# A change to a kernel

A Trainium2 kernel in Tile. Each change is traced through the code before it is run; then its result is given, and at the end why.

## The inputs

From the reference program:

~~~python
D_MODEL = 1024
BATCH = 1
SEQ = 256
DEPTH = 2
D_MLSTM = D_MODEL
N_MLSTM_HEADS = 4
MLSTM_HEAD_DIM = D_MLSTM // N_MLSTM_HEADS
D_CONV = D_MODEL
N_CONV_GROUPS = 8
D_MIX = D_MLSTM + D_CONV
D_IN_PROJ = 2 * D_MLSTM + 2 * D_CONV
MLSTM_CONV_K = 4
CONFORMER_CONV_K = 31
CHUNK = 128
D_FF = 4 * D_MODEL
N_ADA = 6
EPS = 1e-6
DEPTH_2 = 1
MEM_LEN = 256
RMS_EPS = 1e-6
NEG_INF = -1e30
FORCE = 1e6
POOL_WINDOWS = (2, 4, 8, 16)
POOL_GROUPS = len(POOL_WINDOWS)
POOL_GROUP_DIM = D_MODEL // 8
POOL_WIDTH = POOL_GROUPS * POOL_GROUP_DIM
NSA_HEADS = 16
NSA_KV_HEADS = 4
NSA_GROUP = NSA_HEADS // NSA_KV_HEADS
HEAD_DIM = 64
NSA_WIDTH = NSA_HEADS * HEAD_DIM
KV_WIDTH = NSA_KV_HEADS * HEAD_DIM
CMP_LEN = 32
CMP_STRIDE = 16
SEL_BLOCK = 64
N_SELECT = 16
WINDOW = 512
NSA_Q_BLOCK = 64
X_HEADS = 4
X_HEAD_DIM = 128
X_WIDTH = X_HEADS * X_HEAD_DIM
N_BUCKETS = 32
MAX_DISTANCE = 128
PEER_HEADS = 8
N_KEYS = 128
N_EXPERTS = N_KEYS * N_KEYS
PEER_QDIM = 256
PEER_HALF = PEER_QDIM // 2
def setup_inputs(seed=0):
    out = dict(first_inputs(seed))
    for name, value in second_inputs(seed + 1).items():
        if name != "x":
            out[name + "_2"] = value
    return out
def setup_inputs(seed=0):
    import zlib
    import numpy as np
    out = dict(_drawn_inputs(seed))
    spreads = {}
    factors = {'b_conv_m': 5.224,
     'g_mh': 3.716,
     'b_dw': 3.966,
     'g_cn': 2.967,
     'b_cn': 8.0,
     'pe_k_2': 64.0,
     'g_mem_2': 8.0,
     'g_ffn_2': 5.874,
     'rel_bias_2': 3.061,
     'pool_scale_2': 3.895}
    for name, (base, spread) in spreads.items():
        noise = np.random.default_rng([zlib.crc32(name.encode()), seed]).standard_normal(out[name].shape)
        drawn = base * np.exp(spread * noise) if base else spread * noise
        out[name] = __import__('jax').numpy.asarray(drawn.astype(out[name].dtype))
    for name, factor in factors.items():
        out[name] = (out[name] * factor).astype(out[name].dtype)
    return out
~~~

## The kernel

This version passes the check below. Parts that the changes do not touch are left out, as marked.

~~~python
import math
from contextlib import ExitStack
import concourse.bass as bass
import concourse.tile as tile
from concourse import mybir
from concourse._compat import with_exitstack
F32 = mybir.dt.float32
F32R = mybir.dt.float32r
U32 = mybir.dt.uint32
AF = mybir.ActivationFunctionType
OP = mybir.AluOpType
PSUM = bass.MemoryType.PSUM
P = 128
T = 256
D = 1024
KC = 8
L1 = 2
N_B = 101
STORE = 72
EPS = 1e-6
COLS = {}
NCOL = 0
for _l in range(L1):
    for _n, _w in (("b_ada", 48), ("g_pre_mix", 8), ("g_post_mix", 8), ("g_pre_mlp", 8), ("g_post_mlp", 8),
                   ("b_conv_m", 8), ("g_mh", 8), ("b_dw", 8), ("g_cn", 8), ("b_cn", 8),
                   ("w_conv_m", 32), ("w_dw", 256), ("b_gi", 1), ("b_gf", 1)):
        COLS[_n, _l] = (NCOL, _w)
        NCOL += _w
for _n, _w in (("c", 8), ("g_mix_2", 8), ("pool_scale_2", 4), ("g_mem_2", 8), ("g_ffn_2", 8), ("g_final_2", 8)):
    COLS[_n] = (NCOL, _w)
    NCOL += _w
CONST = {}
NCONST = 0
for _n, _w in (("ident", 128), ("sel_i", 128), ("sel_f", 128), ("sel_b", 512), ("diag", 32), ("has", 1), ("rcnt", 64)):
    CONST[_n] = (NCONST, _w)
    NCONST += _w
class Stream:
    RAW, HI, LO = 4, 4, 3
    def __init__(self, nc, pool):
        self.nc, self.pool = nc, pool
        self.units = []
        self.n_dma = self.n_hi = self.n_lo = self.n_use = 0
        self.raw, self.hi, self.lo = {}, {}, {}
        self.sub = nc.vector
    def add(self, ap):
        self.units.append(ap)
    def pump(self):
        nc, n = self.nc, len(self.units)
        while True:
            moved = False
            while self.n_dma < n and self.n_dma < self.n_lo + self.RAW:
                t = self.pool.tile([P, KC, P], F32, name="wraw", tag="wraw", bufs=self.RAW)
                nc.sync.dma_start(t, self.units[self.n_dma])
                self.raw[self.n_dma] = t
                self.n_dma += 1
                moved = True
            i = self.n_hi
            if i < self.n_dma and i < self.n_use + self.HI:
                self.hi[i] = self.pool.tile([P, KC, P], F32R, name="whi", tag="whi", bufs=self.HI)
                nc.scalar.copy(self.hi[i], self.raw[i])
                self.n_hi += 1
                moved = True
            i = self.n_lo
            if i < self.n_hi and i < self.n_use + self.LO:
                self.lo[i] = self.pool.tile([P, KC, P], F32R, name="wlo", tag="wlo", bufs=self.LO)
                self.sub.tensor_tensor(out=self.lo[i], in0=self.raw.pop(i), in1=self.hi[i].bitcast(F32),
                                       op=OP.subtract)
                self.n_lo += 1
                moved = True
            if not moved:
                break
    def next(self):
        self.pump()
        i = self.n_use
        assert i < self.n_lo
        self.n_use += 1
        return self.hi.pop(i), self.lo.pop(i)
@with_exitstack
def build(ctx: ExitStack, tc: tile.TileContext, A, out, stop=None):
    nc = tc.nc
    ctx.enter_context(tc.manual_schedule())
    ADA = 3.0
    const = ctx.enter_context(tc.tile_pool(name="const", bufs=1))
    wp = ctx.enter_context(tc.tile_pool(name="wp", bufs=1))
    act = ctx.enter_context(tc.tile_pool(name="act", bufs=11))
    sm = ctx.enter_context(tc.tile_pool(name="sm", bufs=2))
    ps = ctx.enter_context(tc.tile_pool(name="ps", bufs=1, space=PSUM))
    dram = ctx.enter_context(tc.tile_pool(name="dram", bufs=1, space=bass.MemoryType.DRAM))
    b1_stack = ExitStack()
    b1 = b1_stack.enter_context(tc.tile_pool(name="b1", bufs=1))
    def big(name, shape=(P, KC, T), dt=F32):
        return act.tile(list(shape), dt, name=name, tag="act")
    def small(name, n=T, bufs=2):
        return sm.tile([P, n], F32, name=name, tag=name, bufs=bufs)
    def mm_bank():
        return ps.tile([P, 512], F32, name="mm", tag="mm", bufs=2)
    def aux_bank():
        return ps.tile([P, 512], F32, name="aux", tag="aux", bufs=2)
    def acc_bank():
        return ps.tile([P, 512], F32, name="acc", tag="acc", bufs=4)
    mm = nc.tensor.matmul
    sc = nc.scalar
    ve = nc.vector
    cols = const.tile([P, NCOL], F32, name="cols")
    nc.sync.dma_start(cols, A["cols"])
    def col(name, l=None, i=0, n=1):
        o, w = COLS[(name, l)] if l is not None else COLS[name]
        return cols[:, o + i:o + i + n]
    x = const.tile([P, KC, T], F32, name="x")
    nc.sync.dma_start(x, A["xT"])
    cst = const.tile([P, NCONST], F32, name="cst")
    nc.sync.dma_start(cst, A["cst"])
    def cc(name, i=0, n=None):
        o, w = CONST[name]
        return cst[:, o + i:o + i + (n or w)]
    ident = cc("ident")
    eps = const.tile([P, 1], F32, name="eps")
    nc.gpsimd.memset(eps, EPS)
    ones = {}
    for d in (1, 128, 256):
        ones[d] = const.tile([P, P], F32, name=f"ones{d}")
        nc.gpsimd.memset(ones[d], 1.0 / d)
    table = [None]
    def tab(name):
        if table[0] != name:
            sc.preload_act_table_set(name)
            table[0] = name
    LNEXP, SILU, EXP = "natural_log_exp_and_others", "silu_and_others", "exp_and_others"
    pending = []
    def flush():
        while pending:
            pending.pop(0)()
    def split_chunk(src, hi, lo):
        sc.copy(hi, src)
        pending.append(lambda: ve.tensor_tensor(out=lo, in0=src, in1=hi.bitcast(F32), op=OP.subtract))
    later = []
    def run_later():
        while later:
            later.pop(0)()
    bgq, fillq = [], []
    credit = [0.0]
    def bg(budget):
        credit[0] += budget
        while bgq and credit[0] > 0:
            try:
                credit[0] -= next(bgq[0]) or 1.0
            except StopIteration:
                bgq.pop(0)
        if not bgq:
            credit[0] = 0.0
    def fill(n):
        while n > 0 and fillq:
            try:
                next(fillq[0])
                n -= 1
            except StopIteration:
                fillq.pop(0)
    def finish(g):
        for _ in g:
            pass
    ws = Stream(nc, wp)
    def three(o, hi, lo, rhs, start, stop):
        xh, xl = rhs
        mm(o, hi, xh, start=start, stop=False)
        mm(o, hi, xl, start=False, stop=False)
        mm(o, lo, xh, start=False, stop=stop)
    def unit(rhs, o, start, stop):
        flush()
        hi, lo = ws.next()
        for k in range(KC):
            three(o, hi[:, k, :], lo[:, k, :], rhs[k], start and k == 0, stop and k == KC - 1)
            if k == 3:
                run_later()
    def unit_pair(rhs, outs):
        flush()
        w = [ws.next() for _ in outs]
        for k in range(KC):
            for o, (hi, lo) in zip(outs, w):
                three(o, hi[:, k, :], lo[:, k, :], rhs[k], k == 0, k == KC - 1)
            if k == 3:
                run_later()
    def pairs(hi, lo):
        return [(hi[:, k, :], lo[:, k, :]) for k in range(KC)]
    def sum_acc(o, sq, k):
        mm(o[:, :T], ones[1], sq, start=k == 0, stop=k == KC - 1)
    def rstd_of(o):
        r = small("rs_r")
        tab(LNEXP)
        sc.activation(r, o[:, :T], AF.Ln, bias=eps, scale=1.0 / D)
        sc.activation(r, r, AF.Exp, scale=-0.5)
        return r
    def sumsq(src):
        o = aux_bank()
        for k in range(KC):
            q = small("sq", bufs=2)
            sc.activation(q, src[:, k, :], AF.Square)
            sum_acc(o, q, k)
        return o
# ... lines 199 to 213 left out
    def premod(l, g, isc):
        s = b1.tile([P, KC], F32, name="premod", tag="premod", bufs=2)
        ve.scalar_tensor_tensor(out=s, in0=mods[l][:, isc * 8:isc * 8 + 8], scalar=1.0, in1=col(g, l, n=8),
                                op0=OP.add, op1=OP.mult)
        return s
    def gated(l, g, igt):
        s = b1.tile([P, KC], F32, name="gated", tag="gated", bufs=2)
        ve.tensor_tensor(out=s, in0=mods[l][:, igt * 8:igt * 8 + 8], in1=col(g, l, n=8), op=OP.mult)
        return s
    def evict_y(o, y, k, gcol, so):
        q = small("sq", bufs=2)
        sc.activation(q, o, AF.Square)
        sc.activation(y[:, k, :], o, AF.Identity, scale=gcol[:, k:k + 1])
        later.append(lambda: sum_acc(so, q, k))
    def residual(y, so):
        run_later()
        r = rstd_of(so)
        fill(2)
        o = aux_bank()
        for k in range(KC):
            t = small("ta", bufs=3)
# ... lines 235 to 243 left out
    csil = const.tile([P, KC], F32, name="csil")
    sc.activation(csil, col("c", n=8), AF.Silu)
    crep = const.tile([P, KC, 32], F32, name="crep")
    ve.tensor_copy(crep, csil[:, :, None].to_broadcast([P, KC, 32]))
    mods = [const.tile([P, 48], F32, name=f"mod{l}") for l in range(L1)]
    def ada(l, part, bank, ahead, eng):
        wt = {}
        def load(n):
            if n < 4:
                wt[n] = big("wada", (P, 2, D))
                eng.dma_start(wt[n], A["w_ada"][l, 2 * n * P:2 * (n + 1) * P, part * D:(part + 1) * D].rearrange(
                    "(a p) d -> p a d", a=2))
        for n in range(ahead):
            load(n)
        yield ADA
        o = bank()
        for n in range(4):
            w = wt.pop(n)
            for a in range(2):
                for g in range(4):
                    mm(o[32 * g:32 * g + 32, 0:T], crep[:, 2 * n + a, :], w[:, a, g * T:(g + 1) * T],
                       start=n == 0 and a == 0, stop=n == 3 and a == 1, tile_position=(0, 32 * g))
            load(n + ahead)
            yield ADA
        row = b1.tile([P, 512], F32, name="wide", tag="wide", bufs=3)
        sc.copy(row[:, 0:T], o[:, 0:T])
        yield 1.0
        tr = bank()
        for b in range(2):
            nc.tensor.transpose(tr[:, b * P:(b + 1) * P], row[:, b * P:(b + 1) * P], ident)
        m = mods[l][:, part * 8:(part + 1) * 8]
        src = tr[:, 0:T].rearrange("p (b g r) -> p g b r", b=2, g=4)[:, :, :, 0]
        ve.tensor_tensor(out=m.rearrange("p (g b) -> p g b", b=2), in0=src,
                         in1=col("b_ada", l, part * 8, 8).rearrange("p (g b) -> p g b", b=2), op=OP.add)
        yield 1.0
    rvd = dram.tile([16, 384], F32, name="rvd")
    def bias_rows():
        relx = b1.tile([33, 16], F32, name="relx")
        nc.gpsimd.memset(relx[32:33, :], -1e30)
        nc.sync.dma_start(relx[0:32, :], A["rel"])
        oh = b1.tile([P, 512], F32, name="wide", tag="wide", bufs=3)[0:33, 0:384]
        nc.sync.dma_start(oh, A["buckets"])
        o = aux_bank()
        mm(o[0:16, 0:384], relx, oh, start=True, stop=True)
        rv = b1.tile([P, 512], F32, name="wide", tag="wide", bufs=3)[0:16, 0:384]
        ve.tensor_copy(rv, o[0:16, 0:384])
        nc.gpsimd.dma_start(rvd, rv)
    memo = {}
    def memory_prep():
        mt = big("mem")
        nc.gpsimd.dma_start(mt, A["memT"])
        yield
        o = aux_bank()
        for k in range(KC):
            q = small("sq", bufs=2)
# ... lines 299 to 310 left out
            split_chunk(t, hi[:, k, :], lo[:, k, :])
            if k % 2:
                yield
        memo["h"] = pairs(hi, lo)
        memo["kv"] = big("mkv", (P, 2, 4, T))
        yield
    def memory_keys():
        for c in range(4):
            o = mm_bank()
            hi, lo = ws.next()
            for k in range(KC):
                three(o[:, :T], hi[:, k, :], lo[:, k, :], memo["h"][k], k == 0, k == KC - 1)
                if k % 2:
                    yield
            sc.copy(memo["kv"][:, 0, c, :], o[:, :T])
    def memory_values():
        outs = [mm_bank(), mm_bank()]
        for _ in token_major(memo["h"], outs, 4, 512):
            yield
        for s in range(2):
            sc.copy(memo["kv"][:, 1, 2 * s:2 * s + 2, :].rearrange("p a b -> p (a b)"), outs[s])
    def token_major(rhs, outs, n_units, n):
        per = 1024 // n
        for u in range(n_units):
            hi, lo = ws.next()
            h2 = hi.rearrange("p a b -> p (a b)")
            l2 = lo.rearrange("p a b -> p (a b)")
            for s in range(2):
                for i in range(per):
                    k = u * per + i
                    xh, xl = rhs[k][0][:, s * P:(s + 1) * P], rhs[k][1][:, s * P:(s + 1) * P]
                    wh, wl = h2[:, i * n:(i + 1) * n], l2[:, i * n:(i + 1) * n]
                    o = outs[s][:, 0:n]
                    mm(o, xh, wh, start=k == 0, stop=False)
                    mm(o, xh, wl, start=False, stop=False)
                    mm(o, xl, wh, start=False, stop=k == KC - 1)
                    if n == 512 or i % 2:
                        yield
    if stop is None or stop < 2:
        for l in range(L1 if stop is None else stop + 1):
            for u in range(54):
                ws.add(A["wA"][l, u])
            if l == 1 and stop is None:
                for u in range(4):
                    ws.add(A["wB"][u])
            for u in range(54, 118):
                ws.add(A["wA"][l, u])
    if stop is None or stop >= 2:
        for u in range(4 if stop is None else 0, N_B):
            ws.add(A["wB"][u])
        for j in range(STORE):
            ws.add(A["pu"][j])
        for j in range(P):
            if j + STORE < P:
                ws.add(A["pu"][j + STORE])
            ws.add(A["pv"][:, j, :].rearrange("i (c d) -> i c d", c=KC))
    apad = [b1.tile([P, 288], F32, name=f"apad{i}") for i in range(2)]
    xpad = [b1.tile([P, 3 + T], F32, name=f"xpad{i}") for i in range(3)]
    for t in apad + xpad:
        nc.gpsimd.memset(t, 0.0)
    cvd = [dram.tile([D, 288], F32, name=f"cvd{l}") for l in range(L1)]
    def layer(l, xo):
        h = modulated(x, xo, premod(l, "g_pre_mix", 1), mods[l][:, 0:8], l == 0)
        tab(SILU)
        wg = b1.tile([P, 24, 32], F32, name="wg", tag="wg", bufs=1)
        nc.gpsimd.dma_start(wg, A["wg"][l])
        if l == 0:
            bgq.extend(ada(0, n, acc_bank, 2, nc.gpsimd) for n in (2, 3, 4))
        else:
            bgq.extend(ada(1, n, acc_bank, 2, nc.gpsimd) for n in (2, 3, 4, 5))
        win = {}
        def conv_load(c):
            if c >= KC:
                return
            r = b1.tile([P, 4, 284], F32, name="cwin", tag="cwin", bufs=2)
            src = cvd[l][:, :]
            for j in range(4):
                nc.sync.dma_start(r[32 * j:32 * j + 32],
                                    bass.AP(tensor=src.tensor, offset=src.offset + c * P * 288 + j,
                                            ap=[[288, 32], [32 * 288, 4], [1, 284]]))
            t = b1.tile([P, 32, 32], F32, name="ctap", tag="ctap", bufs=2)
            nc.gpsimd.tensor_tensor(out=t, in0=col("w_dw", l, c * 32, 32)[:, :, None].to_broadcast([P, 32, 32]),
                                    in1=cc("diag")[:, None, :].to_broadcast([P, 32, 32]), op=OP.mult)
            win[c] = (r, t)
        def conv31(c):
            o = aux_bank()
            r, t = win.pop(c)
            for k in range(8):
                for g in range(4):
                    mm(o[32 * g:32 * g + 32, 0:T], t[:, g * 8 + k, :], r[:, g, 4 * k:4 * k + T], start=k == 0,
                       stop=k == 7, tile_position=(0, 32 * g))
                if k % 2:
                    yield
            conv_load(c + 2)
            sc.activation(cv[:, c, :], o[:, 0:T], AF.Identity, bias=col("b_dw", l, c), scale=0.5)
        def conv_norm(c2):
            mu = aux_bank()
            cp2 = cv[:, 2 * c2:2 * c2 + 2, :].rearrange("p a b -> p (a b)")
            mm(mu, ones[128], cp2, start=True, stop=True)
            ve.tensor_tensor(out=cp2, in0=cp2, in1=mu, op=OP.subtract)
            sq = b1.tile([P, 512], F32, name="wide", tag="wide", bufs=3)
            sc.activation(sq, cp2, AF.Square)
            yield
            mm(mu, ones[128], sq, start=True, stop=True)
            s2 = b1.tile([P, 512], F32, name="wide", tag="wide", bufs=3)
            tab(LNEXP)
            sc.activation(s2, mu, AF.Ln, bias=eps)
            sc.activation(s2, s2, AF.Exp, scale=-0.5)
            ve.tensor_tensor(out=cp2, in0=cp2, in1=s2, op=OP.mult)
            yield
        for c in range(KC):
            ob, oa = mm_bank(), mm_bank()
            if c == 0:
                unit_pair(h, [ob[:, :T], oa[:, :T]])
            else:
                unit(h, ob[:, :T], True, True)
            sg = small("sg")
            sc.activation(sg, ob[:, :T], AF.Tanh, scale=0.5)
            bg(1)
            if c:
                unit(h, oa[:, :T], True, True)
            ap = apad[c % 2]
            ve.scalar_tensor_tensor(out=ap[:, 30:286], in0=sg, scalar=1.0, in1=oa[:, :T], op0=OP.add, op1=OP.mult)
            nc.gpsimd.dma_start(cvd[l][c * P:(c + 1) * P, :], ap)
            bg(1)
        conv_load(0)
        conv_load(1)
        xms = {}
        xmh, xml = big("xm_h", dt=F32R), big("xm_l", dt=F32R)
        xch, xcl = big("xc_h", dt=F32R), big("xc_l", dt=F32R)
        def conv4(c):
            t = small("ta", bufs=3)
            xm = xms.pop(c)
            sc.activation(t, xm[:, 0:T], AF.Identity, scale=col("w_conv_m", l, c * 4), bias=col("b_conv_m", l, c))
            for k in range(1, 4):
                ve.scalar_tensor_tensor(out=t, in0=xm[:, k:k + T], scalar=col("w_conv_m", l, c * 4 + k), in1=t,
                                        op0=OP.mult, op1=OP.add)
            xc = small("tb", bufs=3)
            sc.activation(xc, t, AF.Silu)
            split_chunk(xc, xch[:, c, :], xcl[:, c, :])
        sz = big("sz")
        hg = b1.tile([P, KC], F32, name="hg", tag="hg", bufs=2)
        ve.tensor_scalar(hg, col("g_mh", l, n=8), 0.5, None, op0=OP.mult)
        for c in range(KC):
            o = mm_bank()
            unit(h, o[:, :T], True, True)
            xm = xms[c] = xpad[c % 3]
            sc.copy(xm[:, 3:], o[:, :T])
            split_chunk(xm[:, 3:], xmh[:, c, :], xml[:, c, :])
            if c:
                conv4(c - 1)
            bg(1)
            o = mm_bank()
            unit(h, o[:, :T], True, True)
            sc.activation(sz[:, c, :], o[:, :T], AF.Tanh, scale=0.5)
            sc.activation(sz[:, c, :], sz[:, c, :], AF.Identity, scale=hg[:, c:c + 1], bias=hg[:, c:c + 1])
            bg(1)
        conv4(KC - 1)
        bg(1000)
        cv = big("cv")
        for c in range(KC):
            bgq.append(conv31(c))
            if c % 2:
                bgq.append(conv_norm(c // 2))
        flush()
        v = big("v", (P, 2, 4, 256))
        vsum = b1.tile([P, 2, 4], F32, name="vsum", tag="vsum", bufs=1)
        for hp in range(2):
            hi, lo = ws.next()
            for j in range(2):
                hd = 2 * hp + j
                for s in range(2):
                    o = mm_bank()
                    for k in range(2):
                        xh = xmh[:, hd * 2 + k, s * P:(s + 1) * P]
                        xl = xml[:, hd * 2 + k, s * P:(s + 1) * P]
                        wi = (j * 2 + k) * 2
                        wh = hi[:, wi:wi + 2, :].rearrange("p a b -> p (a b)")
                        wl = lo[:, wi:wi + 2, :].rearrange("p a b -> p (a b)")
                        mm(o[:, :T], xh, wh, start=k == 0, stop=False)
                        mm(o[:, :T], xh, wl, start=False, stop=False)
                        mm(o[:, :T], xl, wh, start=False, stop=k == 1)
                    sc.activation(v[:, s, hd, :], o[:, :T], AF.Copy, accum_out=vsum[:, s, hd:hd + 1])
        vT = big("vT")
        def transpose_v(c2):
            o = aux_bank()
            for j in range(2):
                c = 2 * c2 + j
                for s in range(2):
                    nc.tensor.transpose(o[:, j * T + s * P:j * T + (s + 1) * P],
                                        v[:, s, c // 2, (c % 2) * P:(c % 2 + 1) * P], ident)
            ve.tensor_copy(vT[:, 2 * c2:2 * c2 + 2, :].rearrange("p a b -> p (a b)"), o)
        q, kk = big("q"), big("k")
        n = 0
        for dst in (q, kk):
            for hp in range(2):
                hi, lo = ws.next()
                for j in range(2):
                    hd = 2 * hp + j
                    for m in range(2):
                        o = mm_bank()
                        for k in range(2):
                            wi = (j * 2 + k) * 2 + m
                            three(o[:, :T], hi[:, wi, :], lo[:, wi, :],
                                  (xch[:, hd * 2 + k, :], xcl[:, hd * 2 + k, :]), k == 0, k == 1)
                        sc.copy(dst[:, hd * 2 + m, :], o[:, :T])
                transpose_v(n)
                n += 1
        go = aux_bank()
        for i in (4, 5, 2, 3, 0, 1):
            for g in range(4):
                n = i * 4 + g
                src = (q, kk, vT)[n // 8][:, n % 8, :]
                mm(go[32 * g:32 * g + 32, :T], wg[:, n, :], src, start=i == 4, stop=i == 1,
                   tile_position=(0, 32 * g))
        rows = big("rows")
        gsb = rows[:, 0, :]
        ve.tensor_copy(gsb, go[:, :T])
        bg(1)
        gp = aux_bank()
        mm(gp[:, 0:T], cc("sel_f"), gsb, start=True, stop=True)
        mm(gp[:, T:], cc("sel_i"), gsb, start=True, stop=True)
        fg, ig, ft = rows[:, 1, :], rows[:, 2, :], rows[:, 3, :]
        bcum, rr, mx, emt = rows[:, 4, :], rows[:, 5, :], rows[:, 6, :], rows[:, 7, :]
        tab(LNEXP)
        sc.activation(ft, gp[:, 0:T], AF.Abs, bias=col("b_gf", l))
        sc.activation(ft, ft, AF.Exp, scale=-1.0)
        sc.activation(ft, ft, AF.Ln, bias=1.0)
        ve.tensor_scalar(fg, gp[:, 0:T], col("b_gf", l), 0.0, op0=OP.add, op1=OP.min)
        ve.tensor_scalar(ig, gp[:, T:], col("b_gi", l), None, op0=OP.add)
        ss = []
        def scores(hd):
            so = acc_bank()
            ss.append(so)
            for k in range(2):
                kc = hd * 2 + k
                mm(so[:, 0:T], kk[:, kc, 0:P], q[:, kc, :], start=k == 0, stop=k == 1)
            for k in range(2):
                kc = hd * 2 + k
                mm(so[:, T:384], kk[:, kc, P:], q[:, kc, P:], start=k == 0, stop=k == 1)
# ... lines 551 to 556 left out
        bg(2)
        rT = aux_bank()
        for s in range(2):
            nc.tensor.transpose(rT[:, s * P:(s + 1) * P], rr[:, s * P:(s + 1) * P], ident)
        ve.tensor_tensor_scan(mx, one_row, rr, 0.0, op0=OP.mult, op1=OP.max)
        negm = b1.tile([P, 512], F32, name="wide", tag="wide", bufs=3)[:, 0:384]
        ve.tensor_scalar(negm[:, 0:T], mx, -1.0, None, op0=OP.mult)
        ve.tensor_scalar(negm[:, T:], mx[:, P:], -1.0, None, op0=OP.mult)
        rc = b1.tile([P, 2, 4], F32, name="rc", tag="rc", bufs=1)
        ve.tensor_copy(rc, rT[:, 0:T].rearrange("p (s h r) -> p s h r", s=2, h=4)[:, :, :, 0])
        ve.tensor_tensor(out=emt, in0=bcum, in1=mx, op=OP.add)
        nv = b1.tile([P, 2, 4], F32, name="nv", tag="nv", bufs=1)
# ... lines 569 to 571 left out
        def weights(hd):
            wb = mm_bank()
            mm(wb[:, 0:384], cc("sel_b", hd * P, P), negm, start=True, stop=True)
            w = b1.tile([P, 384], F32, name="mw", tag="mw", bufs=2)
            tab(LNEXP)
            sc.activation(w[:, 0:T], wb[:, 0:T], AF.Exp, bias=rc[:, 0, hd:hd + 1])
            sc.activation(w[:, T:], wb[:, T:384], AF.Exp, bias=rc[:, 1, hd:hd + 1])
            for o in (0, T):
                nc.gpsimd.affine_select(w[:, o:o + P], w[:, o:o + P], pattern=[[1, P]], compare_op=OP.is_ge,
                                        fill=0.0, base=0, channel_multiplier=-1)
            wts.append(w)
        weights(0)
        sc.activation(emt, emt, AF.Exp, scale=-1.0)
        den = aux_bank()
        nsb = big("nsb")
        for hd in range(4):
            for s in range(2):
                ve.tensor_scalar(v[:, s, hd, :], v[:, s, hd, :], nv[:, s, hd:hd + 1], None, op0=OP.add)
            sw = b1.tile([P, 384], F32, name="msw", tag="msw", bufs=2)
# ... lines 591 to 594 left out
            bg(1)
            no = acc_bank()
            for e in range(2):
                mm(no[:, e * T:(e + 1) * T], v[:, 0, hd, e * P:(e + 1) * P], sw[:, 0:T], start=True, stop=False)
                mm(no[:, e * T + P:(e + 1) * T], v[:, 1, hd, e * P:(e + 1) * P], sw[:, T:], start=False, stop=True)
            mm(den[32 * hd:32 * hd + 32, 0:T], ones[1][:, 0:32], sw[:, 0:T], start=True, stop=False,
               tile_position=(0, 32 * hd))
            mm(den[32 * hd:32 * hd + 32, P:T], ones[1][:, 0:32], sw[:, T:], start=False, stop=True,
               tile_position=(0, 32 * hd))
            sq = b1.tile([P, 512], F32, name="wide", tag="wide", bufs=3)
            sc.activation(sq, no, AF.Square)
            ve.tensor_tensor(out=nsb[:, 2 * hd:2 * hd + 2, :], in0=no.rearrange("p (a b) -> p a b", a=2),
                             in1=sz[:, 2 * hd:2 * hd + 2, :], op=OP.mult)
            for e in range(2):
                mm(den[32 * hd:32 * hd + 32, T:], ones[256][:, 0:32], sq[:, e * T:(e + 1) * T], start=e == 0,
                   stop=e == 1, tile_position=(0, 32 * hd))
        dd, vv = rows[:, 0, :], rows[:, 1, :]
        sc.activation(dd, den[:, 0:T], AF.Abs)
        ve.tensor_tensor(out=dd, in0=dd, in1=emt, op=OP.max)
        ve.scalar_tensor_tensor(out=dd, in0=dd, scalar=EPS, in1=dd, op0=OP.mult, op1=OP.mult)
        ve.tensor_tensor(out=vv, in0=den[:, T:], in1=dd, op=OP.add)
        ve.tensor_scalar(vv, vv, 1e18, None, op0=OP.min)
        tab(LNEXP)
        sc.activation(vv, vv, AF.Ln)
        sc.activation(vv, vv, AF.Exp, scale=-0.5)
        bg(4)
        hmh, hml = big("hm_h", dt=F32R), big("hm_l", dt=F32R)
        for hd in range(4):
            o = acc_bank()
            mm(o[:, 0:T], cc("sel_b", hd * P, P), vv, start=True, stop=True)
            for e in range(2):
                c = hd * 2 + e
                ve.tensor_tensor(out=nsb[:, c, :], in0=nsb[:, c, :], in1=o[:, 0:T], op=OP.mult)
                flush()
                split_chunk(nsb[:, c, :], hmh[:, c, :], hml[:, c, :])
            bg(1)
        bg(10000)
        ah, al = big("a_h", dt=F32R), big("a_l", dt=F32R)
        hm = pairs(hmh, hml)
        accs = [acc_bank() for _ in range(4)]
        yo = [accs[m // 2][:, (m % 2) * T:(m % 2 + 1) * T] for m in range(KC)]
        tab(SILU)
        if l == 1 and stop is None:
            bgq.append(memory_prep())
        for m in range(KC):
            unit(hm, yo[m], m % 2 == 0, False)
            sc.activation(cv[:, m, :], cv[:, m, :], AF.Silu, bias=col("b_cn", l, m), scale=col("g_cn", l, m))
            split_chunk(cv[:, m, :], ah[:, m, :], al[:, m, :])
            bg(1)
        if l == 0:
            fillq.append(ada(0, 5, mm_bank, 4, nc.gpsimd))
            fill(1)
        elif stop is None:
            fillq.append(memory_keys())
        gc = gated(l, "g_post_mix", 2)
        y = big("y")
        so = aux_bank()
        for m in range(KC):
            unit(pairs(ah, al), yo[m], False, m % 2 == 1)
            bg(1)
            if m % 2:
                evict_y(yo[m - 1], y, m - 1, gc, so)
                evict_y(yo[m], y, m, gc, so)
        bg(1000)
        xo = residual(y, so)
        h = modulated(x, xo, premod(l, "g_pre_mlp", 4), mods[l][:, 24:32])
        fill(1000)
        accs = [acc_bank() for _ in range(4)]
        yo = [accs[m // 2][:, (m % 2) * T:(m % 2 + 1) * T] for m in range(KC)]
        gc = gated(l, "g_post_mlp", 5)
        so = None
        if l == 0 and stop is None:
            bgq.append(ada(1, 0, aux_bank, 2, nc.gpsimd))
        def square(c, o, fh, fl):
            r = small("ta", bufs=3)
            sc.activation(r, o, AF.Relu)
            f = small("tb", bufs=3)
            sc.activation(f, r, AF.Square)
            split_chunk(f, fh[:, c, :], fl[:, c, :])
        for kg in range(4):
            fh, fl = big("f_h", dt=F32R), big("f_l", dt=F32R)
            for c in range(KC):
                if kg == 0 and c < 2:
                    if c == 0:
                        o2 = [mm_bank()[:, :T] for _ in range(2)]
                        unit_pair(h, o2)
                    square(c, o2[c], fh, fl)
                    continue
                o = mm_bank()
                unit(h, o[:, :T], True, True)
                square(c, o[:, :T], fh, fl)
                bg(1)
            if kg == 3:
                y = big("y")
                so = aux_bank()
                if l == 0:
                    fillq.append(ada(1, 1, mm_bank, 4, nc.gpsimd))
                    fill(1)
                elif stop is None:
                    fillq.append(memory_values())
            for m in range(KC):
                unit(pairs(fh, fl), yo[m], kg == 0 and m % 2 == 0, kg == 3 and m % 2 == 1)
                if kg == 3 and m % 2:
                    evict_y(yo[m - 1], y, m - 1, gc, so)
                    evict_y(yo[m], y, m, gc, so)
        return residual(y, so)
    bias_rows()
    if stop is None or stop < 2:
        parts = [ada(0, n, mm_bank, 4, nc.sync) for n in (1, 0)]
        for g in parts:
            next(g)
        xo = sumsq(x)
        for g in parts:
            finish(g)
        for l in range(L1):
            xo = layer(l, xo)
            fill(1000)
            if stop == l:
                break
    else:
        xo = sumsq(x)
    b1_stack.close()
    if stop is not None and stop < 2:
        nc.sync.dma_start(out, x)
        return
    if stop is not None:
        finish(memory_prep())
        flush()
        finish(memory_keys())
        finish(memory_values())
    wk_stack = ctx.enter_context(ExitStack())
    wk = wk_stack.enter_context(tc.tile_pool(name="wk", bufs=1))
    wcmp = big("wcmp", (P, 2, 16, 64))
    nc.sync.dma_start(wcmp, A["wcmp"])
    pe = wk.tile([P, 2, 16], F32, name="pe")
    nc.sync.dma_start(pe, A["pe"])
    wgrp = wk.tile([P, 4, P], F32, name="wgrp")
    nc.sync.dma_start(wgrp, A["wgrp"])
    src = rvd[:, :]
    tzs = []
    for g2 in range(2):
        tz = big("tz", (P, KC, T))
        nc.sync.dma_start(tz, bass.AP(tensor=src.tensor, offset=src.offset + g2 * 8 * 384,
                                      ap=[[1, P], [384, 8], [1, T]]))
        tzs.append(tz)
    kcz = wk.tile([P, 4, 32], F32, name="kcz")
    nc.gpsimd.memset(kcz, 0.0)
    vcx = wk.tile([P, 2, 4, 32], F32, name="vcx")
    nc.gpsimd.memset(vcx, 0.0)
    vcr = wk.tile([P, 4, 4, 64], F32, name="vcr")
    nc.gpsimd.memset(vcr, 0.0)
    tcm = wk.tile([P, 2, 16, 32], F32, name="tcm")
    nc.gpsimd.memset(tcm, -1e30)
    up = wk.tile([P, 16 + T], F32, name="up")
    nc.gpsimd.memset(up[:, 0:16], 0.0)
    mkv = memo["kv"]
    h = modulated(x, xo, col("g_mix_2", n=8), None)
    tab(EXP)
    kz = big("kz", (P, 4, 512))
    nc.gpsimd.memset(kz, 0.0)
    def tokens(i, outs):
        tok = wk.tile([P, 4, T], F32, name="tok", tag="st", bufs=2)
        for c in range(2):
            for hf in range(2):
                r = slice(64 * hf, 64 * hf + 64)
                sc.copy(tok[0:64, 2 * c + hf, :], outs[c][r, :T])
                ve.tensor_copy(tok[64:128, 2 * c + hf, 0:T - 1], outs[c][r, 1:T])
        blk = wk.tile([P, 16, 4, 15], F32, name="blk", tag="pt", bufs=2)
        for l2 in range(0, 16, 8):
            ve.tensor_tensor(out=blk[:, l2:l2 + 8],
# ... lines 765 to 767 left out
    def compress(i, blk):
        o = aux_bank()
        for l in range(16):
            for hf in range(2):
# ... lines 772 to 780 left out
    def spread_vc():
        tr = aux_bank()
        for gp in range(2):
            nc.tensor.transpose(tr[:, gp * P:(gp + 1) * P], vcx[:, gp].rearrange("p a b -> p (a b)"), ident)
        for r in range(4):
            b = slice(32 * r, 32 * r + 32)
            ve.tensor_copy(vcr[b, r].rearrange("p a b -> p (a b)"), tr[b, 0:T])
# ... lines 788 to 795 left out
    bgs = wk.tile([P, 2, 3, 16], F32, name="bgs")
# ... lines 797 to 800 left out
    def spread_gates():
        tr = aux_bank()
        for t in range(2):
            nc.tensor.transpose(tr[:, t * P:(t + 1) * P], bgT[:, t * P:(t + 1) * P], ident)
        ve.tensor_scalar(bgs.rearrange("p t b h -> p t (b h)"),
                         tr[:, 0:T].rearrange("p (t n) -> p t n", t=2)[:, :, 0:48], 1.0, 0.5, op0=OP.add,
                         op1=OP.mult)
        ve.tensor_scalar(bgs[:, 0, 0, :], bgs[:, 0, 0, :], cc("has"), None, op0=OP.mult)
# ... lines 809 to 822 left out
    pct = wk.tile([P, 4, T], F32, name="pct")
    def cmp_steps(g):
        gp = g // 2
        o = aux_bank()
        for r in range(4):
            mm(o[32 * r:32 * r + 32, 0:T], kcz[:, g, :], q[:, gp * 4 + r, :], start=True, stop=True,
# ... lines 829 to 831 left out
        yield
        tr = aux_bank()
        for t in range(2):
            nc.tensor.transpose(tr[:, t * P:(t + 1) * P], s[:, t * P:(t + 1) * P], ident)
        p = wk.tile([P, 2, 4, 32], F32, name="pc", tag="pc", bufs=2)
# ... lines 837 to 839 left out
        m = wk.tile([P, 2, 4], F32, name="cm", tag="cm", bufs=2)
# ... lines 841 to 849 left out
        yield
        tr = aux_bank()
        for t in range(2):
            nc.tensor.transpose(tr[:, t * P:(t + 1) * P], p[:, t].rearrange("p r c -> p (r c)"), ident)
        sc.copy(pct[:, g, :], tr[:, 0:T])
        yield
    def cmp_all():
        gens = [cmp_steps(g) for g in range(4)]
        for n in range(7):
            for g in range(3, -1, -1):
                if 0 <= n - g < 4:
                    next(gens[g])
            yield
    bgq.append(cmp_all())
    for c in range(4):
        o = mm_bank()
# ... lines 866 to 878 left out
    def cross():
# ... lines 880 to 883 left out
        def c1(t, h2):
            if h2 == 0:
                ps_[t] = (wk.tile([P, 4, T], F32, name="xp", tag="st", bufs=2),
                          wk.tile([P, 4], F32, name="xm4", tag="xm4", bufs=2),
                          wk.tile([P, 4], F32, name="xf4", tag="xf4", bufs=2))
            p, m, f = ps_[t]
            o = acc_bank()
            for j in range(2):
                hd = 2 * h2 + j
# ... lines 893 to 900 left out
        def c2(t):
            p, m, f = ps_[t]
            ve.reciprocal(f, f)
            for hd in range(4):
                ve.tensor_scalar(p[:, hd, :], p[:, hd, :], f[:, hd:hd + 1], None, op0=OP.mult)
        def c3(t, h2):
            p = ps_[t][0]
            tr = aux_bank()
            for j in range(2):
                for mb in range(2):
                    nc.tensor.transpose(tr[:, (j * 2 + mb) * P:(j * 2 + mb + 1) * P],
                                        p[:, 2 * h2 + j, mb * P:(mb + 1) * P], ident)
            sc.copy(pt[:, 2 * h2:2 * h2 + 2, :, t * P:(t + 1) * P].rearrange("p a b t -> p (a b) t"),
                    tr.rearrange("p (a t) -> p a t", a=4))
        def c4(hd):
            o = aux_bank()
            for mb in range(2):
                vv = mkv[:, 1].rearrange("p a b -> p (a b)")[:, mb * 512 + hd * P:mb * 512 + (hd + 1) * P]
                mm(o[:, 0:T], vv, pt[:, hd, mb, :], start=mb == 0, stop=mb == 1)
            split_chunk(o[:, 0:T], xo2[0][:, 0, hd, :], xo2[0][:, 1, hd, :])
# ... lines 921 to 936 left out
        for hd in range(0, 4, 2):
            c4(hd)
            c4(hd + 1)
            yield
    bgq.append(cross())
    vt = wk.tile([P, 2, 2, T], F32, name="vt")
    for br in range(2):
# ... lines 944 to 950 left out
    def att_scores(u):
# ... lines 952 to 954 left out
        st = wk.tile([P, 2, 2, ns], F32, name="st", tag="st", bufs=2)
        for i in range(2):
            hd = g * 4 + rp * 2 + i
            o = acc_bank()
            rhs = kz[:, g, :].rearrange("p (b s) -> p b s", b=2)[:, :, 0:ns]
            mm(o[:, 0:2 * ns], q[:, gp * 4 + rp * 2 + i, tch * P:(tch + 1) * P], rhs, start=True, stop=True)
# ... lines 961 to 964 left out
        m = wk.tile([P, 2, 2], F32, name="sm4", tag="sm4", bufs=3)
        m4 = m.rearrange("p i b -> p (i b)")
        ve.tensor_reduce(m4, s4, axis=mybir.AxisListType.X, op=OP.max, negate=True)
        f = wk.tile([P, 2, 2], F32, name="sf4", tag="sf4", bufs=3)
# ... lines 969 to 972 left out
    def att_scale(u, st, f):
        g, tch, rp = u
        s4 = st.rearrange("p i b s -> p (i b) s")
        f4 = f.rearrange("p i b -> p (i b)")
        ve.reciprocal(f4, f4)
        hd = g * 4 + rp * 2
        ve.tensor_tensor(out=f, in0=f, in1=bgs[:, tch, 1:3, hd:hd + 2].rearrange("p b h -> p h b"), op=OP.mult)
        for n in range(4):
            ve.tensor_scalar(s4[:, n, :], s4[:, n, :], f4[:, n:n + 1], None, op0=OP.mult)
    def att_transpose(u, st):
        g, tch, rp = u
        nb = 2 if tch else 1
        pt = wk.tile([P, 2 * nb, 2, P], F32, name="pt", tag="pt", bufs=2)
        for b2 in range(nb):
            tr = aux_bank()
            for j in range(2):
                br, sb = (b2, j) if nb == 2 else (j, 0)
# ... lines 990 to 995 left out
    def att_values(u, pt):
# ... lines 997 to 999 left out
        r = slice(64 * hf, 64 * hf + 64)
        o = acc_bank()
        for n in range(2 * nb):
            br, sb = (n // 2, n % 2) if nb == 2 else (n, 0)
# ... lines 1004 to 1011 left out
    def attention():
        onhl.extend((big("on_h", dt=F32R), big("on_l", dt=F32R)))
        us = [(g, tch, rp) for g in range(4) for rp in range(2) for tch in (1, 0)]
        n = len(us)
# ... lines 1016 to 1029 left out
    def pool_mix(g, pl):
        o = mm_bank()
        mm(o[:, :T], wgrp[:, g, :], pl, start=True, stop=True)
        t = small("tb", bufs=3)
        sc.activation(t, o[:, :T], AF.Copy, scale=col("pool_scale_2", i=g))
        split_chunk(t, plh[:, g, :], pll[:, g, :])
    for g in range(4):
# ... lines 1037 to 1042 left out
        while d < w:
            b = small("pa", 16 + T, bufs=2)
            ve.tensor_tensor(out=b[:, d:], in0=a[:, d:], in1=a[:, 0:16 + T - d], op=OP.add)
            nc.gpsimd.memset(b[:, 0:d], 0.0)
            a = b
            d *= 2
# ... lines 1049 to 1053 left out
        later.append(lambda g=g, pl=pl: pool_mix(g, pl))
        bg(2)
    bg(1000)
    bgq.append(attention())
    mg = big("mg")
    def merge(br, c, y):
# ... lines 1060 to 1074 left out
    def y_half(rh, rl, key):
        def f(o, c):
            if c % 2 == 0:
                half[key] = ws.next()
            hi, lo = half[key]
            for k in range(4):
                n = (c % 2) * 4 + k
                three(o, hi[:, n, :], lo[:, n, :], (rh[:, k, :], rl[:, k, :]), k == 0, k == 3)
        return f
# ... lines 1084 to 1092 left out
    for c in range(KC):
        merge(1, c, lambda o, c: unit(on, o, True, True))
        split_chunk(mg[:, c, :], mgh[:, c, :], mgl[:, c, :])
    xo = aux_bank()
    def project(c, o):
        ve.scalar_tensor_tensor(out=x[:, c, :], in0=o[:, :T], scalar=0.5, in1=x[:, c, :], op0=OP.mult, op1=OP.add)
        sq = small("sq", bufs=2)
        sc.activation(sq, x[:, c, :], AF.Square)
        later.append(lambda: sum_acc(xo, sq, c))
# ... lines 1102 to 1116 left out
    pp = ctx.enter_context(tc.tile_pool(name="pp", bufs=1))
# ... lines 1118 to 1120 left out
    iota = pp.tile([P, P], F32, name="iota")
    nc.gpsimd.iota(iota, pattern=[[1, P]], base=0, channel_multiplier=0, allow_small_or_imprecise_dtypes=True)
    sv = pp.tile([P, 2, 16, 16], F32, name="sv")
    iu = pp.tile([P, 2, 16, 16], U32, name="iu")
    icol, jcol, gcol = [pp.tile([P, T], F32, name=n) for n in ("icol", "jcol", "gcol")]
    def top16(src, val, idx):
        w = pp.tile([P, T], F32, name="tk", tag="tk", bufs=2)[:, 0:src.shape[-1]]
        ve.max(val[:, 0:8], src)
        ve.max_index(idx[:, 0:8], val[:, 0:8], src)
        ve.match_replace(w, val[:, 0:8], src, -3e38)
        ve.max(val[:, 8:16], w)
        ve.max_index(idx[:, 8:16], val[:, 8:16], w)
    def keys(grp, t, bank):
        for i in range(4):
            hp = grp * 4 + i
            top16(bank[:, i * P:(i + 1) * P], sv[:, t, hp, :], iu[:, t, hp, :])
            yield 1.7
    def route(t):
        X = mybir.AxisListType.X
        fi = pp.tile([P, 16, 16], F32, name="fi", tag="fi", bufs=1)
        ve.tensor_copy(fi, iu[:, t])
        cand = pp.tile([P, 8, 16, 16], F32, name="cand", tag="st8", bufs=2)
# ... lines 1143 to 1146 left out
        best = pp.tile([P, 8, 16], F32, name="best", tag="best", bufs=1)
        pos = pp.tile([P, 2, 8, 16], U32, name="pos", tag="pos", bufs=1)
# ... lines 1149 to 1154 left out
        pf = pp.tile([P, 2, 8, 16], F32, name="pf", tag="pf", bufs=1)
        ve.tensor_copy(pf, pos)
        top = pp.tile([P, 8], F32, name="top", tag="top", bufs=1)
# ... lines 1158 to 1160 left out
        sm8 = pp.tile([P, 8], F32, name="sm8", tag="sm8", bufs=1)
# ... lines 1162 to 1166 left out
        for s in range(2):
            eq = pp.tile([P, 8, 16, 16], F32, name="eq", tag="st8", bufs=2)
# ... lines 1169 to 1177 left out
            yield 2.4
        tr = aux_bank()
        for n, d in enumerate(dst):
            nc.tensor.transpose(tr[:, n * P:(n + 1) * P], d, ident)
# ... lines 1182 to 1184 left out
    NB = 4
    KBUD, UBUD, WCOST = 2.6, 2.6, 1.2
    wd = dram.tile([16, P, P * 16], F32, name="wd")
    def onehots(b):
        oa = pp.tile([P, NB, P], F32, name="oa", tag="oa", bufs=2)
        ob = pp.tile([P, NB, P], F32, name="ob", tag="ob", bufs=2)
        for i in range(NB):
            t = b * NB + i
            ve.tensor_scalar(oa[:, i, :], iota, icol[:, t:t + 1], None, op0=OP.is_equal)
            ve.tensor_scalar(ob[:, i, :], iota, jcol[:, t:t + 1], gcol[:, t:t + 1], op0=OP.is_equal, op1=OP.mult)
        return oa, ob
    wts = {}
    def load_w(jb):
        w = pp.tile([P, 16, 8, 16], F32, name="wt", tag="st8", bufs=2)
        nc.sync.dma_start(w.rearrange("p g j t -> p g (j t)"),
                          wd[:, :, jb * 128:(jb + 1) * 128].rearrange("g p n -> p g n"))
        wts[jb] = w
    def weights():
        nxt = onehots(0)
        stg = None
        for b in range(T // NB):
            oa, ob = nxt
            if b + 1 < T // NB:
                nxt = onehots(b + 1)
            o = aux_bank()
            for i in range(NB):
                mm(o[:, i * P:(i + 1) * P], oa[:, i, :], ob[:, i, :], start=True, stop=True)
            if b % 4 == 0:
                stg = pp.tile([P, P, 16], F32, name="stg", tag="st8", bufs=2)
# ... lines 1214 to 1217 left out
        load_w(0)
    ws.sub = nc.gpsimd
    gens = []
    for grp in range(4):
        while any(g.gi_frame is not None for g in gens[:max(0, 2 * grp - 2)]):
            bg(1)
        banks = [acc_bank(), acc_bank()]
        for i in range(4):
            hp = grp * 4 + i
# ... lines 1227 to 1230 left out
            def score(i=i, hp=hp, qc=qc, banks=banks):
                for t in range(2):
                    mm(banks[t][:, i * P:(i + 1) * P], qc[:, t * P:(t + 1) * P], sk[:, hp, :], start=True, stop=True)
            later.append(score)
            bg(KBUD)
        def select(grp=grp, banks=banks):
            for t in range(2):
                g = keys(grp, t, banks[t])
                gens.append(g)
                bgq.append(g)
        later.append(select)
    later.append(lambda: bgq.extend([route(0), route(1), weights()]))
    store = [big(f"store{i}") for i in range(STORE // 8)]
    def slot(j):
        j %= STORE
        return store[j // 8][:, j % 8, :]
    def u_unit(j):
        o = mm_bank()
        unit(h, o[:, :T], True, True)
        return o
# ... lines 1251 to 1256 left out
    def weighted(j):
        if j % 8 == 0 and j // 8 + 1 < 16:
            load_w(j // 8 + 1)
        w = wts[j // 8][:, :, j % 8, :]
        g = small("ta", bufs=3)
        ve.tensor_tensor(out=g.rearrange("p (a b) -> p a b", a=16), in0=slot(j).rearrange("p (a b) -> p a b", a=16),
                         in1=w, op=OP.mult)
        return g
    def split(g):
        gh = pp.tile([P, T], F32R, name="gh", tag="gh", bufs=2)
        gl = pp.tile([P, T], F32R, name="gl", tag="gl", bufs=2)
        split_chunk(g, gh, gl)
        flush()
        return gh, gl
    accs = [acc_bank() for _ in range(4)]
    yo = [accs[m // 2][:, (m % 2) * T:(m % 2 + 1) * T] for m in range(KC)]
    nxt = split(weighted(0))
    for j in range(P):
# ... lines 1275 to 1282 left out
        for c in range(KC):
            mm(yo[c], hi[:, c, :], gh, start=j == 0 and c % 2 == 0, stop=False)
            mm(yo[c], lo[:, c, :], gh, start=False, stop=False)
            mm(yo[c], hi[:, c, :], gl, start=False, stop=j == P - 1 and c % 2 == 1)
    xo = aux_bank()
    for c in range(KC):
        ve.tensor_tensor(out=x[:, c, :], in0=x[:, c, :], in1=yo[c], op=OP.add)
# ... lines 1290 to 1298 left out
def layout(inp):
    import numpy as np
    f = {k: np.asarray(v) for k, v in inp.items()}
    def colmat(v, w):
        return v.reshape(w, P).T
    def actT(v):
        return v.reshape(T, KC, P).transpose(2, 1, 0)
    cols = np.zeros((P, NCOL), np.float32)
    def put(name, l, a):
        o, w = COLS[(name, l)] if l is not None else COLS[name]
        cols[:, o:o + w] = a
    for l in range(L1):
        put("b_ada", l, colmat(f["b_ada"][l], 48))
        for n in ("g_pre_mix", "g_post_mix", "g_pre_mlp", "g_post_mlp", "b_conv_m", "g_mh", "b_dw", "g_cn", "b_cn"):
            put(n, l, colmat(f[n][l], 8))
        put("w_conv_m", l, f["w_conv_m"][l].reshape(4, 8, P).transpose(2, 1, 0).reshape(P, 32))
# ... lines 1315 to 1325 left out
    def putc(name, a):
        o, w = CONST[name]
        cst[:, o:o + w] = a
# ... lines 1329 to 1335 left out
    def tiles(w):
        K, M = w.shape
        return w.reshape(K // P, P, M // P, P).transpose(2, 1, 0, 3)
# ... lines 1339 to 1364 left out
    def kvc(i):
        return w2[:, o_kv + 256 * i:o_kv + 256 * (i + 1)]
    def rows(w, n):
        return w.reshape(w.shape[0] * n // 1024 // P, 1024 // n, P, n).transpose(0, 2, 1, 3).reshape(-1, P, KC, P)
    def halves(w):
        t = tiles(w)
        return t.reshape(4, 2, P, 4, P).transpose(0, 2, 1, 3, 4).reshape(4, P, KC, P)
# ... lines 1372 to 1407 left out
def kernel(**inputs):
# ... lines 1409 to 1413 left out
    aps = {n: nc.dram_tensor(n, a.shape, mybir.dt.from_np(a.dtype), kind="ExternalInput").ap()
           for n, a in arrays.items()}
    out = nc.dram_tensor("out", (P, KC, T), F32, kind="ExternalOutput").ap()
# ... lines 1417 to 1421 left out
~~~

## The check

Each version is built for the chip and then run in the instruction-level simulator with its race detector on. The run must end, and the outputs must be finite and agree with the reference within bounds. A version can fail by a data race, a semaphore race, a deadlock, NaN or inf, wrong values, a read of memory that it has not written, or a refusal by the build. The simulator fills memory that was never written with NaN and refuses most reads of bytes that still belong to an earlier tile. Tile gives a tile its slot at its first write; tiles of one tag take their slots in the order in which the code first writes them, while other ready work may be reordered; a deadlock over slots is found when the kernel is built. The race detector takes semaphore waits and drains, with what follows from them, as order. Queue order serves between TensorE's matmuls and transposes, except in the row-tile case below; on another engine it does not order a compute instruction's write after an earlier compute instruction's read, whatever the distance. It also counts as data races, when nothing orders them, two engines on one PSUM bank and 32-partition quadrant, reads included; two matmuls from different row tiles of one tiling mode into one bank and quadrant; and two Pool instructions in which different Q7 cores both read or both write the same 16 partitions, the cores being counted from each operand's start partition. A wait on an engine's compute instruction covers its earlier compute instructions. Most reads of SBUF or PSUM bytes last written under another tensor's name are refused, padding included.

## Change 1, to the kernel above

~~~diff
--- before.py
+++ after.py
@@ -79,7 +79,7 @@
 def build(ctx: ExitStack, tc: tile.TileContext, A, out, stop=None):
     nc = tc.nc
     ctx.enter_context(tc.manual_schedule())
-    ADA = 3.0
+    ADA = 2.8
     const = ctx.enter_context(tc.tile_pool(name="const", bufs=1))
     wp = ctx.enter_context(tc.tile_pool(name="wp", bufs=1))
     act = ctx.enter_context(tc.tile_pool(name="act", bufs=11))
@@ -375,9 +375,9 @@
         wg = b1.tile([P, 24, 32], F32, name="wg", tag="wg", bufs=1)
         nc.gpsimd.dma_start(wg, A["wg"][l])
         if l == 0:
-            bgq.extend(ada(0, n, acc_bank, 2, nc.gpsimd) for n in (2, 3, 4))
+            bgq.extend(ada(0, n, acc_bank, 2, nc.gpsimd) for n in (2, 3))
         else:
-            bgq.extend(ada(1, n, acc_bank, 2, nc.gpsimd) for n in (2, 3, 4, 5))
+            bgq.append(ada(1, 4, acc_bank, 2, nc.gpsimd))
         win = {}
         def conv_load(c):
             if c >= KC:
@@ -438,13 +438,15 @@
         xms = {}
         xmh, xml = big("xm_h", dt=F32R), big("xm_l", dt=F32R)
         xch, xcl = big("xc_h", dt=F32R), big("xc_l", dt=F32R)
-        def conv4(c):
+        def taps(c):
             t = small("ta", bufs=3)
             xm = xms.pop(c)
             sc.activation(t, xm[:, 0:T], AF.Identity, scale=col("w_conv_m", l, c * 4), bias=col("b_conv_m", l, c))
             for k in range(1, 4):
                 ve.scalar_tensor_tensor(out=t, in0=xm[:, k:k + T], scalar=col("w_conv_m", l, c * 4 + k), in1=t,
                                         op0=OP.mult, op1=OP.add)
+            return t
+        def conv4(c, t):
             xc = small("tb", bufs=3)
             sc.activation(xc, t, AF.Silu)
             split_chunk(xc, xch[:, c, :], xcl[:, c, :])
@@ -457,21 +459,23 @@
             xm = xms[c] = xpad[c % 3]
             sc.copy(xm[:, 3:], o[:, :T])
             split_chunk(xm[:, 3:], xmh[:, c, :], xml[:, c, :])
+            bg(1)
             if c:
-                conv4(c - 1)
-            bg(1)
+                conv4(c - 1, t)
             o = mm_bank()
             unit(h, o[:, :T], True, True)
             sc.activation(sz[:, c, :], o[:, :T], AF.Tanh, scale=0.5)
             sc.activation(sz[:, c, :], sz[:, c, :], AF.Identity, scale=hg[:, c:c + 1], bias=hg[:, c:c + 1])
+            t = taps(c)
             bg(1)
-        conv4(KC - 1)
-        bg(1000)
+        conv4(KC - 1, t)
         cv = big("cv")
         for c in range(KC):
             bgq.append(conv31(c))
             if c % 2:
                 bgq.append(conv_norm(c // 2))
+        if l == 0:
+            bgq.append(ada(0, 4, acc_bank, 2, nc.gpsimd))
         flush()
         v = big("v", (P, 2, 4, 256))
         vsum = b1.tile([P, 2, 4], F32, name="vsum", tag="vsum", bufs=1)
@@ -661,10 +665,11 @@
         fill(1000)
         accs = [acc_bank() for _ in range(4)]
         yo = [accs[m // 2][:, (m % 2) * T:(m % 2 + 1) * T] for m in range(KC)]
-        gc = gated(l, "g_post_mlp", 5)
         so = None
         if l == 0 and stop is None:
-            bgq.append(ada(1, 0, aux_bank, 2, nc.gpsimd))
+            bgq.extend(ada(1, n, aux_bank, 2, nc.gpsimd) for n in (0, 2, 3))
+        elif l == 1:
+            bgq.append(ada(1, 5, aux_bank, 2, nc.gpsimd))
         def square(c, o, fh, fl):
             r = small("ta", bufs=3)
             sc.activation(r, o, AF.Relu)
@@ -685,6 +690,8 @@
                 square(c, o[:, :T], fh, fl)
                 bg(1)
             if kg == 3:
+                bg(1000)
+                gc = gated(l, "g_post_mlp", 5)
                 y = big("y")
                 so = aux_bank()
                 if l == 0:
@@ -694,6 +701,7 @@
                     fillq.append(memory_values())
             for m in range(KC):
                 unit(pairs(fh, fl), yo[m], kg == 0 and m % 2 == 0, kg == 3 and m % 2 == 1)
+                bg(1)
                 if kg == 3 and m % 2:
                     evict_y(yo[m - 1], y, m - 1, gc, so)
                     evict_y(yo[m], y, m, gc, so)
~~~

### Trace

1. The diff, hunk by hunk.
 - `ADA = 2.8`: the credit an `ada` step costs, so where its instructions fall in the trace.
 - Layer start: l=0 queues parts 2, 3 (was 2, 3, 4) and l=1 queues part 4 (was 2 to 5). Tags `act`, `acc`, `wide`, and `mods`.
 - `conv4` is split into `taps(c)` (tag `ta`, `xpad`) and `conv4(c, t)` (tag `tb`, `xch`/`xcl`).
 - The loop is reordered and `bg(1000)` after it is removed.
 - `ada(0, 4, acc_bank, ...)` is queued behind `conv31`/`conv_norm` for l=0.
 - MLP: parts 0, 2, 3 of layer 1 (l=0) or part 5 (l=1) are queued on `aux_bank`; `gated(l, "g_post_mlp", 5)` moves to kg=3 behind a new `bg(1000)`; a `bg(1)` is added in each m trip.

2. Does removing `bg(1000)` leave an `ada` half emitted? One `ada` yields `ADA` once after the first loads, four times in its n loop, then 1.0 twice: 5 × 2.8 + 2 = 16. Layer 0 queues two, so 32. The first c loop gives 8 × 2 = 16 and the second 8 × 2 = 16, so 32 as well, exactly equal. `while bgq and credit[0] > 0` keeps stepping while credit is positive. The last step costs 1.0, and if it is still to come at the 32nd call, credit before it is about 1, far above rounding error, so it is taken. That last step contains the write of `m`. At worst a finished generator stays at the head and is popped by `StopIteration` at no cost. Credit then stands at 0 or a rounding error from it. Layer 1 queues only 16. Closed: every instruction of those parts is emitted before `cv`.

3. Is each `mods` part written before it is read?
 - Layer 0: parts 1, 0 are finished before the loop over l; 2 and 3 by step 2. Part 4 is drained by `bg(10000)` before `ah`, ahead of `premod(l, "g_pre_mlp", 4)`. Part 5 comes from `fillq` and `fill(1000)` before the MLP, ahead of the moved `gated`.
 - Layer 1: parts 0, 2, 3 cost 48. The credit given before kg=3's drain is 6+8+8+8 from the c loops and 24 from the m loops, 54; `bg(1000)` empties the queue in any case. Part 1 is in `fillq`, drained by `fill(1000)` after `layer(0)`. Part 4 is done in layer 1's first loop, of cost 16 against 16 or more. Part 5 is, at the latest, drained by the `bg(1000)` directly above `gc = gated(l, "g_post_mlp", 5)`.
 All reads have an earlier writer in the trace, so Tile records the dependency.

4. Can `ada(0, 4, acc_bank)` take an `acc` slot while the four `ss` banks are held? If it did in the head loop, `no` for head 0 would need a bank whose reader, the later product for head 1, stands behind DVE work that reads `no`. That would be a cycle, so the credit has to be counted. Ahead of part 4 stand eight `conv31` with four yields each, 32, and four `conv_norm` with two each, 8: 40 in all. Printed credit through the head loop is 1 + 2 + 4 = 7; `bg(4)` and four more `bg(1)` bring 15. Lines 551 to 556, 569 to 571 and 591 to 594 are left out and are not guessed at; they would have to add more than 30 credits to reach it. On the printed lines part 4 runs only inside `bg(10000)`.

5. State at `bg(10000)`. All `ss` and `no` banks have their last readers emitted, and each `o[:, 0:T]` of the `sel_b` loop has been read by its two multiplies. The one pending closure is the subtract for `nsb` chunk 7, which touches SBUF only. Hence `o` and `tr` of part 4 get `acc` slots, and `accs` asks for four only afterwards, when `tr` has been read by the add into `m`. In tag `act`, live tiles are `cv`, `nsb`, `hm_h`, `hm_l`: four, plus two or three `wada`, under 11. `wide` has three slots; `negm` and the head-loop `sq` tiles are finished by then, and `row` is one.

6. The taps reorder. Trip 0: `t` is not read since `if c:` is false; `taps(0)` binds it after `unit`. Trip 1: `conv4(0, t)` reads it, then `taps(1)` takes a new `ta`. Trip 7: `conv4(6, t)`, then `taps(7)`, and `conv4(KC - 1, t)` closes the loop. One `ta` tile is live at a time against three slots, and `ada` uses none. `xpad[c % 3]` is read by `taps(c)` in the same trip, before `xpad` of trip c+3 is rewritten; the split's subtract is flushed in the `unit` that follows. The zeroed columns 0 to 2 stay untouched.

7. Is a pending subtract lost or late? `conv4(c - 1, t)` appends after the split of `xm`; the next `unit` calls `flush()` and issues both. For chunk 7 the explicit `flush()` before `v` issues it, ahead of every matmul on `xcl`. The `Silu` calls still run under `tab(SILU)`, since `conv_norm`, which changes the table, enters the queue later.

8. Do `aux` banks suffice in the MLP? The printed MLP lines before kg=3 allocate no `aux`; the previous residual and modulation have already returned. Generators run one after another, each with `o` and then `tr`, on two slots. `so` is taken after `bg(1000)`, when `tr` of the last has been read. In kg=3's m trips `bgq` is empty, so the added `bg(1)` only resets credit and cannot interleave with `evict_y`.

9. PSUM accumulation: the new `bg(1)` places `ada` matmuls between `unit` calls that accumulate into `yo`. The Trainium skill's PSUM page says a first matmul clears written bits over its own 2 KiB bank and the quadrants it writes. `yo` lies in `acc` banks and `ada` in `aux` banks, so partial sums survive. The four column tiles of `ada` are in separate quadrants, each opened with its own start.

10. `act` slots in layer 1's MLP, the tightest new place: `h` 2, memory `hi`/`lo` 2, `mkv` 1, `f_h`/`f_l` 2, `wada` 2 to 3: nine or ten of 11. In kg 0 the credit is 6 + 8 = 14, which equals the five 2.8 steps, so the `wada` readers are emitted around the end of kg 0. Even a remainder into kg 1 meets dead kg 0 `f` tiles. In layer 0 the memory tiles are absent, and `ada(1, 1, mm_bank, 4, ...)` with its four loads starts after the drain. No allocation waits on a reader traced later.

11. `gc` moved: the only printed reads of the MLP's `gc` are the `evict_y` calls under kg=3, after the assignment. Tag `gated` has two slots and the post-mix column is finished. The new operands are existing tiles on the same engines.

12. Weighing: no fault is found. The riskiest new access is part 4's `acc_bank` behind the convolution generators; it is closed by the count of 40 against 15 and by `bg(10000)` standing before `accs`. The left-out lines of the layer carry the residual doubt, as a deadlock. The forecast is a pass.

Verdict before the run: it passes the check (chance of passing: 88 in 100).

### Result

The version passed the check.

## Why change 1 passed

A near version read memory that it had not written, or went out of bounds:

~~~text
RuntimeError: Attempt to read data for sbuf tensor mod1_97 (id: 16) accessed memory that's uninitialized
~~~

From that version to this one:

~~~diff
--- before.py
+++ after.py
@@ -666,5 +666,4 @@
         accs = [acc_bank() for _ in range(4)]
         yo = [accs[m // 2][:, (m % 2) * T:(m % 2 + 1) * T] for m in range(KC)]
-        gc = gated(l, "g_post_mlp", 5)
         so = None
         if l == 0 and stop is None:
@@ -693,4 +692,5 @@
             if kg == 3:
                 bg(1000)
+                gc = gated(l, "g_post_mlp", 5)
                 y = big("y")
                 so = aux_bank()
~~~

The likeliest break is the layer-1 gate. `gated` reads `mods[l][:, igt * 8:igt * 8 + 8]`, here columns 40 to 47 of `mod1`, and in layer 1 only `ada(1, 5, aux_bank, 2, nc.gpsimd)` writes them. The change moves that generator from the start of the layer to the MLP. Queuing it emits nothing; `bg` does.

In this version the `bg(1)` calls, and at the latest `bg(1000)` under `if kg == 3:`, run the queue dry, and only then does `gc = gated(l, "g_post_mlp", 5)` read. The gate's first use, `evict_y`, comes later still.

The near version read the gate ahead of the `bgq.append`, so the read was traced before its writer existed. Tile orders an access after earlier traced ones and never makes a read wait for a write traced later. The message names `mod1_97`, uninitialized. That fits layer 1 alone: layer 0's part 5 comes from `ada(0, 5, mm_bank, 4, nc.gpsimd)` and `fill(1000)`, before either position of the gate. In the kernel before the change, part 5 stood in `bgq` from the start of layer 1 and `bg(1000)` emptied it before `cv`.

The deciding rule, write before read in trace order, comes from the code and the message. The simulator's pass settles nothing about the chip.

The trace in hindsight. The forecast was right. Step 3 decided it: part 5 is "drained by the `bg(1000)` directly above" at the latest, which is the order the near version lacked.

The recounts agree: 5 × 2.8 + 2 = 16 per `ada`; 32 queued against 32 credited; 6 + 8 + 8 + 8 + 24 = 54 against 48; 32 + 8 = 40 ahead of part 4 against 15 printed credits.

Step 4 rested partly on left-out layer lines and step 10 on the left-out parts of `modulated` and `memory_prep`. The pass settles both doubts: no cycle over `acc` or `act` slots was found at the build.

To carry over. When work run by a background queue is moved later, check for every layer that the queue is drained before the first read of what it writes; a generator that is only queued has written nothing, and a constant tile read ahead of it is uninitialized.
